# Token-phase projection start-up, weight staging order, and the per-token norm factor broadcast through DRAM

A Trainium2 kernel in Tile, reviewed for correctness before it was run.

## The reference

~~~python
import math
import jax, jax.numpy as jnp
from jax import lax
import numpy as np
D_MODEL = 1024
BATCH = 1
SEQ = 4096
DEPTH = 1
DEC_BATCH = 1
DEC_SEQ = 32
PAST_LEN = 1024
CHUNK = 64
Q_BLOCK = 128
MIX_WIDTH = D_MODEL
ATTN_WIDTH = MIX_WIDTH // 2
POOL_WIDTH = MIX_WIDTH - ATTN_WIDTH
N_HEADS = 4
HEAD_DIM = ATTN_WIDTH // (2 * N_HEADS)
ROT_DIM = HEAD_DIM // 4
ROPE_THETA = 500000.0
POOL_WINDOWS = (2, 4, 8, 16)
N_POOL_GROUPS = len(POOL_WINDOWS)
POOL_GC = POOL_WIDTH // N_POOL_GROUPS
POOL_HIST = max(POOL_WINDOWS) - 1
IN_WIDTH = 4 * ATTN_WIDTH + 2 * POOL_WIDTH
NORM_EPS = 1e-6
SUBLN_EPS = 1e-5
NEG_INF = -1e30
kernel_name = "hybrid_diffattn_pool_stream_step"
def rmsnorm(x, g, eps=NORM_EPS):
    xf = x.astype(jnp.float32)
    y = xf * lax.rsqrt(jnp.mean(xf * xf, axis=-1, keepdims=True) + eps) * g.astype(jnp.float32)
    return y.astype(x.dtype)
def rope(x, pos):
    inv = ROPE_THETA ** (-jnp.arange(0, ROT_DIM, 2, dtype=jnp.float32) / ROT_DIM)
    ang = pos.astype(jnp.float32)[:, None] * inv[None, :]
    cos = jnp.cos(ang)[None, :, None, None, :]
    sin = jnp.sin(ang)[None, :, None, None, :]
    xf = x.astype(jnp.float32)
    a = xf[..., :ROT_DIM // 2]
    b = xf[..., ROT_DIM // 2:ROT_DIM]
    out = jnp.concatenate([a * cos - b * sin, b * cos + a * sin, xf[..., ROT_DIM:]], axis=-1)
    return out.astype(x.dtype)
def _diff_attn_block(qb, qpos_b, k, v, kpos, lam):
    s = jnp.einsum('bqhjd,bkhjd->bhjqk', qb.astype(jnp.float32), k.astype(jnp.float32)) * (HEAD_DIM ** -0.5)
    mask = (kpos[None, :] // CHUNK) <= (qpos_b[:, None] // CHUNK)
    s = jnp.where(mask[None, None, None], s, NEG_INF)
    p = jax.nn.softmax(s, axis=-1)
    a = p[:, :, 0] - lam * p[:, :, 1]
    return jnp.einsum('bhqk,bkhe->bqhe', a, v.astype(jnp.float32))
def diff_attention(q, k, v, qpos, kpos, lam):
    B, S = q.shape[0], q.shape[1]
    if S > Q_BLOCK and S % Q_BLOCK == 0:
        nb = S // Q_BLOCK
        qb = q.reshape(B, nb, Q_BLOCK, N_HEADS, 2, HEAD_DIM).transpose(1, 0, 2, 3, 4, 5)
        pb = qpos.reshape(nb, Q_BLOCK)
        ob = lax.map(lambda args: _diff_attn_block(args[0], args[1], k, v, kpos, lam), (qb, pb))
        return ob.transpose(1, 0, 2, 3, 4).reshape(B, S, N_HEADS, 2 * HEAD_DIM)
    return _diff_attn_block(q, qpos, k, v, kpos, lam)
def pool_mix(u, hist, pos, w_pool, pool_scale):
    B, S, C = u.shape
    uf = u.astype(jnp.float32)
    z = jnp.concatenate([hist.astype(jnp.float32), uf], axis=1)
    c = jnp.concatenate([jnp.zeros((B, 1, C), jnp.float32), jnp.cumsum(z, axis=1)], axis=1)
    end = c[:, POOL_HIST + 1:POOL_HIST + 1 + S]
    means = []
    for g, w in enumerate(POOL_WINDOWS):
        lo, hi = g * POOL_GC, (g + 1) * POOL_GC
        start = c[:, POOL_HIST + 1 - w:POOL_HIST + 1 - w + S, lo:hi]
        cnt = jnp.minimum(pos + 1, w).astype(jnp.float32)[None, :, None]
        means.append((end[..., lo:hi] - start) / cnt)
    m = jnp.concatenate(means, axis=-1) - uf
    m = jnp.einsum('bsgc,gcd->bsgd', m.reshape(B, S, N_POOL_GROUPS, POOL_GC),
                   w_pool.astype(jnp.float32)).reshape(B, S, C)
    return (m * pool_scale.astype(jnp.float32)).astype(u.dtype)
def hybrid_layer(x, pos, k_hist, v_hist, kpos_all, pool_hist, norm_g, w_in, lq1, lk1, lq2, lk2,
                 subln_g, w_pool, pool_scale, w_out, lam_init):
    B, S, _ = x.shape
    h = rmsnorm(x, norm_g)
    proj = jnp.einsum('bsd,de->bse', h, w_in)
    q, k, v, ga, u, gp = jnp.split(proj, [ATTN_WIDTH, 2 * ATTN_WIDTH, 3 * ATTN_WIDTH,
                                          4 * ATTN_WIDTH, 4 * ATTN_WIDTH + POOL_WIDTH], axis=-1)
    q = rope(q.reshape(B, S, N_HEADS, 2, HEAD_DIM), pos)
    k = rope(k.reshape(B, S, N_HEADS, 2, HEAD_DIM), pos)
    k_rows = k.reshape(B, S, N_HEADS, 2 * HEAD_DIM)
    v_rows = v.reshape(B, S, N_HEADS, 2 * HEAD_DIM)
    k_all = jnp.concatenate([k_hist, k_rows], axis=1)
    v_all = jnp.concatenate([v_hist, v_rows], axis=1)
    Lk = k_all.shape[1]
    lam = (jnp.exp(jnp.sum(lq1.astype(jnp.float32) * lk1.astype(jnp.float32)))
           - jnp.exp(jnp.sum(lq2.astype(jnp.float32) * lk2.astype(jnp.float32))) + lam_init)
    o = diff_attention(q, k_all.reshape(B, Lk, N_HEADS, 2, HEAD_DIM), v_all, pos, kpos_all, lam)
    o = rmsnorm(o, subln_g, SUBLN_EPS) * (1.0 - lam_init)
    a_out = o.reshape(B, S, ATTN_WIDTH).astype(x.dtype) * jax.nn.silu(ga)
    p_out = pool_mix(u, pool_hist, pos, w_pool, pool_scale) * jax.nn.silu(gp)
    y = x + jnp.einsum('bse,ed->bsd', jnp.concatenate([a_out, p_out], axis=-1), w_out)
    new_pool = jnp.concatenate([pool_hist.astype(u.dtype), u], axis=1)[:, -POOL_HIST:]
    return y, k_rows, v_rows, new_pool
def setup_inputs(seed: int = 0) -> dict:
    key = jax.random.key(seed)
    ks = jax.random.split(key, 18)
    nrm = jax.random.normal
    f32 = jnp.float32
    return {
        "x_prompt": nrm(ks[0], (BATCH, SEQ, D_MODEL), f32),
        "x_sample": nrm(ks[1], (DEC_BATCH, DEC_SEQ, D_MODEL), f32),
        "cache_k": nrm(ks[2], (DEPTH, DEC_BATCH, PAST_LEN, N_HEADS, 2 * HEAD_DIM), f32),
        "cache_v": nrm(ks[3], (DEPTH, DEC_BATCH, PAST_LEN, N_HEADS, 2 * HEAD_DIM), f32),
        "state_pool": nrm(ks[4], (DEPTH, DEC_BATCH, POOL_HIST, POOL_WIDTH), f32),
        "norm_g": 1.0 + 0.05 * nrm(ks[5], (DEPTH, D_MODEL), f32),
        "w_in": nrm(ks[6], (DEPTH, D_MODEL, IN_WIDTH), f32) * D_MODEL ** -0.5,
        "lambda_q1": 0.1 * nrm(ks[7], (DEPTH, HEAD_DIM), f32),
        "lambda_k1": 0.1 * nrm(ks[8], (DEPTH, HEAD_DIM), f32),
        "lambda_q2": 0.1 * nrm(ks[9], (DEPTH, HEAD_DIM), f32),
        "lambda_k2": 0.1 * nrm(ks[10], (DEPTH, HEAD_DIM), f32),
        "subln_g": 1.0 + 0.05 * nrm(ks[11], (DEPTH, 2 * HEAD_DIM), f32),
        "w_pool": nrm(ks[12], (DEPTH, N_POOL_GROUPS, POOL_GC, POOL_GC), f32) * POOL_GC ** -0.5,
        "pool_scale": 1.0 + 0.05 * nrm(ks[13], (DEPTH, POOL_WIDTH), f32),
        "w_out": nrm(ks[14], (DEPTH, MIX_WIDTH, D_MODEL), f32) * MIX_WIDTH ** -0.5,
        "final_g": 1.0 + 0.05 * nrm(ks[15], (D_MODEL,), f32),
    }
def reference(x_prompt, x_sample, cache_k, cache_v, state_pool, norm_g, w_in, lambda_q1, lambda_k1,
              lambda_q2, lambda_k2, subln_g, w_pool, pool_scale, w_out, final_g):
    B, S, _ = x_prompt.shape
    DB, DS, _ = x_sample.shape
    L = cache_k.shape[2]
    pos_p = jnp.arange(S, dtype=jnp.int32)
    pos_s = L + jnp.arange(DS, dtype=jnp.int32)
    kpos_s = jnp.concatenate([jnp.arange(L, dtype=jnp.int32), pos_s])
    xp, xs = x_prompt, x_sample
    kp_l, vp_l, pp_l, ks_l, vs_l, ps_l = [], [], [], [], [], []
    for l in range(DEPTH):
        lam_init = 0.8 - 0.6 * math.exp(-0.3 * l)
        shared = (norm_g[l], w_in[l], lambda_q1[l], lambda_k1[l], lambda_q2[l], lambda_k2[l],
                  subln_g[l], w_pool[l], pool_scale[l], w_out[l], lam_init)
        empty_kv = jnp.zeros((B, 0, N_HEADS, 2 * HEAD_DIM), xp.dtype)
        zero_pool = jnp.zeros((B, POOL_HIST, POOL_WIDTH), xp.dtype)
        xp, kp, vp, pp = hybrid_layer(xp, pos_p, empty_kv, empty_kv, pos_p, zero_pool, *shared)
        xs, kn, vn, pn = hybrid_layer(xs, pos_s, cache_k[l], cache_v[l], kpos_s, state_pool[l], *shared)
        kp_l.append(kp); vp_l.append(vp); pp_l.append(pp)
        ks_l.append(kn); vs_l.append(vn); ps_l.append(pn)
    y_prompt = rmsnorm(xp, final_g)
    y_sample = rmsnorm(xs, final_g)
    k_prompt = jnp.stack(kp_l, axis=0)
    v_prompt = jnp.stack(vp_l, axis=0)
    pool_prompt = jnp.stack(pp_l, axis=0)
    k_sample = jnp.stack(ks_l, axis=0)
    v_sample = jnp.stack(vs_l, axis=0)
    pool_sample = jnp.stack(ps_l, axis=0)
    return (y_prompt, y_sample, k_prompt, v_prompt, pool_prompt, k_sample, v_sample, pool_sample)
_drawn_inputs = setup_inputs
def setup_inputs(seed=0):
    import zlib
    import numpy as np
    out = dict(_drawn_inputs(seed))
    spreads = {}
    factors = {'lambda_q1': 26.296,
     'lambda_k1': 40.864,
     'lambda_q2': 32.935,
     'lambda_k2': 50.616,
     'subln_g': 3.386,
     'pool_scale': 3.444}
    for name, (base, spread) in spreads.items():
        noise = np.random.default_rng([zlib.crc32(name.encode()), seed]).standard_normal(out[name].shape)
        drawn = base * np.exp(spread * noise) if base else spread * noise
        out[name] = __import__('jax').numpy.asarray(drawn.astype(out[name].dtype))
    for name, factor in factors.items():
        out[name] = (out[name] * factor).astype(out[name].dtype)
    return out
~~~

## The kernel before

This version passed the check below.

Parts that the change does not touch are left out, as marked.

~~~python
import math
from contextlib import ExitStack
import numpy as np
import concourse.bacc as bacc
import concourse.bass as bass
import concourse.tile as tile
from concourse import mybir
from concourse.bass_utils import run_bass_kernel_spmd
F32 = mybir.dt.float32
F32R = mybir.dt.float32r
BF16 = mybir.dt.bfloat16
AF = mybir.ActivationFunctionType
ALU = mybir.AluOpType
AX = mybir.AxisListType
PSUM = bass.MemoryType.PSUM
DRAM = bass.MemoryType.DRAM
P = 128
D = 1024
NK = D // P
SEQ = 4096
DEC = 32
PAST = 1024
TOK = SEQ + DEC
NB = SEQ // P
NH = 4
HIST = 15
LAM_INIT = 0.2
WINDOWS = (2, 4, 8, 16)
SHRINK = 2.0 ** -20
CLIP = 2.0 ** 64
NEG = -1e30
SAMPLE_AT = 40
LAG = 6
FILL = 1.25
UNIT = 2
LAST = [7, 6, 31, 30, 5, 4, 29, 28, 3, 2, 27, 26, 1, 0, 25, 24, 23, 22, 8, 9, 21, 20, 19, 18, 17, 16, 15, 14, 13, 12, 11, 10]
FIRST = [7, 6, 5, 4, 15, 14, 13, 12, 31, 30, 0, 1, 29, 28, 2, 3, 27, 26, 25, 24, 23, 22, 8, 9, 21, 20, 10, 11, 19, 18, 17, 16]
FILL0 = 1.6
FV = 1.5
KG = (1,3,5)
PACE = [2,4,6]
AFTER = {1: 12, 2: 15}
CSA = 7
N0 = 8
KEEP = 10
ORDER = [7, 6, 5, 4, 31, 30, 0, 1, 29, 28, 2, 3, 27, 26, 25, 24, 23, 22, 8, 9, 21, 20, 10, 11, 19, 18, 17, 16, 15, 14, 13, 12]
def attention_chunks(nk):
    full, rem = divmod(nk, 1024)
    out = []
    if rem:
        pad, pieces = 0, [max(rem, 256)]
        if rem == 640:
            pad, pieces = 128, [384, 256]
        elif rem > 512:
            pieces = [512, rem - 512]
        out.append((full * 1024, rem, pad, pieces))
    for g in range(full):
        out.append((g * 1024, 1024, 0, [512, 512]))
    return out
def encoder(tc, a, o):
    nc = tc.nc
    V, S, G, T = nc.vector, nc.scalar, nc.gpsimd, nc.tensor
    dma = nc.sync.dma_start
    rdma = nc.gpsimd.dma_start
    with ExitStack() as es:
        def pool(name, bufs, **kw):
            return es.enter_context(tc.tile_pool(name=name, bufs=bufs, reuse_waits="tile", **kw))
        const = pool("const", 1)
        big = pool("big", 1)
        mid = pool("mid", 16)
        st = pool("st", 4)
        sm = pool("sm", 8)
        tiny = pool("tiny", 5)
        dram = pool("dram", 1, space=DRAM)
        q_scr = dram.tile([NH, 2, 2, 64, TOK], F32R, name="q_scr")
        k_scr = dram.tile([NH, 2, 2, 64, TOK], F32R, name="k_scr")
        v_scr = dram.tile([NH, P, NB + 1, P], F32, name="v_scr")
        g_scr = dram.tile([4, P, TOK], F32, name="g_scr")
        gp_scr = dram.tile([2, 4, P, TOK], F32R, name="gp_scr")
        x_scr = dram.tile([TOK, D], F32, name="x_scr")
        w_scr = dram.tile([2, P, 8, D], F32R, name="w_scr")
        o_scr = dram.tile([TOK, NH * P], F32, name="o_scr")
        def m_tile(shape, dt=F32, name="m"):
            return mid.tile(shape, dt, tag="m", name=name)
        def b_tile(i, shape, name="b"):
            return big.tile(shape, F32R, tag=f"big{i}", name=name)
        def s_tile(shape, dt=F32, name="s"):
            return sm.tile(shape, dt, tag="s", name=name)
        def t_tile(shape, name):
            return tiny.tile(shape, F32, name=name)
        def split(hi, lo, src):
            S.copy(hi, src)
            V.tensor_sub(lo, src, hi)
        def mm3(ps, lh, ll, rh, rl, first, last):
            T.matmul(ps, lh, rh, start=first, stop=False)
            T.matmul(ps, lh, rl, start=False, stop=False)
            T.matmul(ps, ll, rh, start=False, stop=last)
        one = pool("one", 1, space=PSUM)
        two = pool("two", 3, space=PSUM)
        def p2_tile(name):
            return two.tile([P, 1024], F32, tag="two", name=name)
        def p1_tile(tag, name):
            return one.tile([P, 512], F32, tag=tag, name=name)
        latest, stages = [None], []
        def pace(t, after):
            G.tensor_copy(t, after)
        def load_w(src, cols, scale, slot):
            width = sum(c1 - c0 for c0, c1 in cols)
            w = []
            for k in range(NK):
                if k % 2 == 0:
                    t = b_tile(slot + k // 2, [P, 2, 2, 768], "w")
                w.append((t[:, k % 2, 0], t[:, k % 2, 1]))
                stg = m_tile([P, 768], name="wst")
                stages.append(stg)
                x = 0
                for c0, c1 in cols:
                    dma(stg[:, x:x + c1 - c0], src[k * P:(k + 1) * P, c0:c1])
                    x += c1 - c0
                hi, lo = w[k][0][:, :width], w[k][1][:, :width]
                S.activation(hi, stg[:, :width], AF.Copy, scale=scale[:, k:k + 1])
                V.scalar_tensor_tensor(lo, stg[:, :width], scale[:, k:k + 1], hi.bitcast(F32),
                                       op0=ALU.mult, op1=ALU.subtract)
            return w
        gcol = const.tile([P, NK], F32, name="gcol")
        dma(gcol, a["gcol"])
        ident = const.tile([P, P], F32, name="ident")
        early = ExitStack()
        econst = early.enter_context(tc.tile_pool(name="econst", bufs=1, reuse_waits="tile"))
        etiny = early.enter_context(tc.tile_pool(name="etiny", bufs=2, reuse_waits="tile"))
        cs = econst.tile([P, NB + 1, 2, 8], F32, name="cs")
        ones = const.tile([P, P], F32, name="ones")
        rx = const.tile([P, NB + 1], F32, name="rx")
        rxq = const.tile([P, NB + 1], F32, name="rxq")
        ss = const.tile([P, NB + 1], F32, name="ss")
        sqs = const.tile([P, NB + 1, NH], F32, name="sqs")
        sink = const.tile([P, P], BF16, name="sink")
        def square(out, src, m, x, h):
            S.activation(out[:m], src, AF.Square, scale=SHRINK, accum_out=sqs[:m, x, h:h + 1])
        lamv = const.tile([P, 1], F32, name="lamv")
        shift = const.tile([P, 1], F32, name="shift")
        def lam_in():
            lv = s_tile([P, 4, 64], name="lv")
            dma(lv, a["lam"])
            lpr = s_tile([P, 2, 64], name="lpr")
            V.tensor_mul(lpr, lv[:, 0::2, :], lv[:, 1::2, :])
            lsum = t_tile([P, 2], "lsum")
            V.tensor_reduce(lsum, lpr, axis=AX.X, op=ALU.add)
            lexp = t_tile([P, 2], "lexp")
            S.activation(lexp, lsum, AF.Exp)
            V.tensor_sub(lamv, lexp[:, 1:2], lexp[:, 0:1])
            V.tensor_scalar_add(lamv, lamv, -LAM_INIT)
            labs = t_tile([P, 1], "labs")
            V.tensor_reduce(labs, lamv, axis=AX.X, op=ALU.max, apply_absolute_value=True)
            V.tensor_scalar(shift, labs, 2.0 ** 60, -60.0 * math.log(2.0), op0=ALU.is_gt, op1=ALU.mult)
        def token_phase():
            pieces = [(0, 0, 512, 0, 0), (0, 512, 768, 1, 0), (1, 0, 256, 1, 256), (1, 256, 768, 2, 0)]
            def block_in(b):
                t0, m = b * P, (P if b < NB else DEC)
                xt = st.tile([P, NK, P], F32, tag="st", name="xt")
                if b in AFTER:
                    pace(xt[0:1, 0, 0:1], stages[AFTER[b]][0:1, 0:1])
                dma(xt[:, :, :m], a["xT"][:, t0:t0 + m].rearrange("(k p) t -> p k t", p=P))
                src = xt[:, :, :m]
                xh = m_tile([P, NK, P], F32R, name="xh")
                xl = m_tile([P, NK, P], F32R, name="xl")
                split(xh[:, :, :m], xl[:, :, :m], src)
                return [b, t0, m, xh, xl, None, [None] * 3]
            def norms(blk):
                b, t0, m = blk[:3]
                xn = m_tile([P, D], name="xn")
                dma(xn[:m], a["xn"][t0:t0 + m, :])
                junk = s_tile([P, D], BF16, name="junk")
                S.activation(junk[:m], xn[:m], AF.Square, accum_out=ss[:m, b:b + 1])
                V.tensor_scalar(ss[:m, b:b + 1], ss[:m, b:b + 1], 1.0 / D, 1e-6, op0=ALU.mult, op1=ALU.add)
                V.reciprocal(ss[:m, b:b + 1], ss[:m, b:b + 1])
                S.activation(rx[:m, b:b + 1], ss[:m, b:b + 1], AF.Sqrt)
                V.tensor_scalar_mul(rxq[:m, b:b + 1], rx[:m, b:b + 1], 0.125)
                blk[5] = m_tile([P, D], name="qk")
            def accumulate(blk, ws, i, k):
                b, t0, m, xh, xl, qk, banks = blk
                wi, c0, c1, kind, x = pieces[i]
                if banks[kind] is None:
                    banks[kind] = p2_tile("ps")[:, 0:512]
                mm3(banks[kind][:m, x:x + c1 - c0], xh[:, k, :m], xl[:, k, :m], ws[wi][k][0][:, c0:c1],
                    ws[wi][k][1][:, c0:c1], k == 0, k == NK - 1)
            def project(blk, ws, i):
                for k in range(NK):
                    accumulate(blk, ws, i, k)
            def evacuate(blk, kind):
                b, t0, m, xh, xl, qk, banks = blk
                ps = banks[kind]
                if kind == 0:
                    V.tensor_scalar_mul(qk[:m, 0:512], ps[:m], rxq[:m, b:b + 1])
                elif kind == 1:
                    S.activation(qk[:m, 512:1024], ps[:m], AF.Copy, scale=rx[:m, b:b + 1])
                else:
                    v = s_tile([P, 512], name="v")
                    S.activation(v[:m], ps[:m], AF.Copy, scale=rx[:m, b:b + 1])
                    dma(o["v_prompt"][t0:t0 + m, :] if b < NB else o["v_sample"], v[:m])
                    dma(v_scr[:, :m, b].rearrange("h t e -> t h e"), v[:m].rearrange("t (h e) -> t h e", h=NH))
            def rotate(blk):
                b, t0, m, xh, xl, qk, banks = blk
                ab = qk[:m].rearrange("t (g d) -> t g d", d=64)[:, :, 0:16].rearrange("t g (z f) -> t g z f", z=2)
                rc = s_tile([P, 16, 2, 8], name="rc")
                rs = s_tile([P, 16, 2, 8], name="rs")
                bc = lambda i: cs[:m, b, i].unsqueeze(1).unsqueeze(1).to_broadcast([m, 16, 2, 8])
                G.tensor_mul(rc[:m], ab, bc(0))
                G.tensor_mul(rs[:m], ab, bc(1))
                G.tensor_sub(ab[:, :, 0], rc[:m, :, 0], rs[:m, :, 1])
                G.tensor_add(ab[:, :, 1], rc[:m, :, 1], rs[:m, :, 0])
                dma(o["k_prompt"][t0:t0 + m, :] if b < NB else o["k_sample"], qk[:m, 512:1024])
            def transposes(blk):
                b, t0, m, xh, xl, qk, banks = blk
                for i, scr in ((0, q_scr), (1, k_scr)):
                    tp = p1_tile("tp" if i == 0 else "av", "tp").rearrange("p (h t) -> p h t", h=NH)
                    for h in range(NH):
                        T.transpose(tp[:, h, :m], qk[:m, i * 512 + h * P:i * 512 + (h + 1) * P], ident[:m, :m])
                    hi = s_tile([P, NH, P], F32R, name="hi")
                    lo = s_tile([P, NH, P], F32R, name="lo")
                    split(hi[:, :, :m], lo[:, :, :m], tp[:, :, :m])
                    for l, t in ((0, hi), (1, lo)):
                        dma(scr[:, l, :, :, t0:t0 + m].rearrange("h j d t -> (j d) h t").bitcast(F32),
                            t[:, :, :m].bitcast(F32))
            blk = block_in(0)
            ws = [load_w(a["w_in"], [(0, 768)], gcol, 0)]
            norms(blk)
            for t in (cs[0:1, 0, 0, 0:1], ident[0:1, 0:1]):
                pace(t, stages[CSA][0:1, 0:1])
            dma(cs, a["cossin"])
            dma(ident, a["ident"])
            V.memset(ones, 1.0)
            ws.append(load_w(a["w_in"], [(768, 1536)], gcol, 4))
            for k in range(NK):
                accumulate(blk, ws, 0, k)
                accumulate(blk, ws, 1, k)
            evacuate(blk, 0)
            nxt = block_in(1)
            for k in range(NK):
                accumulate(blk, ws, 2, k)
                accumulate(blk, ws, 3, k)
            evacuate(blk, 1)
            rotate(blk)
            evacuate(blk, 2)
            norms(nxt)
            for b in range(1, NB - 1):
                last, blk = blk, nxt
                project(blk, ws, 0)
                evacuate(blk, 0)
                transposes(last)
                nxt = block_in(b + 1)
                project(blk, ws, 1)
                project(blk, ws, 2)
                evacuate(blk, 1)
                rotate(blk)
                norms(nxt)
                project(blk, ws, 3)
                evacuate(blk, 2)
            lam_in()
            tail = [nxt]
            tail.append(block_in(NB))
            norms(tail[-1])
            for i, t in enumerate(tail):
                project(t, ws, 0)
                evacuate(t, 0)
                if i == 0:
                    transposes(blk)
                project(t, ws, 1)
            ws2 = [load_w(a["w_in"], [(1536, 2048), (2048, 2176), (2560, 2688)], gcol, 0)]
            next(channel)
            for t in tail:
                project(t, ws, 2)
                evacuate(t, 1)
                rotate(t)
                project(t, ws, 3)
                evacuate(t, 2)
            for t in tail:
                transposes(t)
            ws2.append(load_w(a["w_in"], [(2176, 2560), (2688, 3072)], gcol, 4))
            return ws2
        def channel_phase():
            wph = econst.tile([P, 4, P], F32R, name="wph")
            wpl = econst.tile([P, 4, P], F32R, name="wpl")
            wps = s_tile([P, 4, P], name="wps")
            dma(wps, a["w_pool"].rearrange("g c d -> c g d"))
            split(wph, wpl, wps)
            icnt = econst.tile([P, 4, 16], F32, name="icnt")
            dma(icnt, a["icnt"])
            hist = econst.tile([P, 4, 16], F32, name="hist")
            G.memset(hist, 0.0)
            shist = econst.tile([P, 4, 16], F32, name="shist")
            G.memset(shist, 0.0)
            dma(shist[:, :, 1:16], a["spT"].rearrange("(g p) t -> p g t", p=P))
            spans = [(i * 512, 512) for i in range(7)] + [(3584, 256), (3840, 288)]
            def span_in(t0, n):
                bc = s_tile([P, 512], name="bc")
                bps = p1_tile("av", "bps")
                for i in range((n + P - 1) // P):
                    m = min(P, n - i * P)
                    b = t0 // P + i
                    dg = etiny.tile([P, P], F32, name="dg")
                    V.tensor_scalar_mul(dg[:m, :m], ident[:m, :m], rx[:m, b:b + 1])
                    T.matmul(bps[:, i * P:i * P + m], ones[:m, :], dg[:m, :m], start=True, stop=True)
                S.copy(bc[:, :n], bps[:, :n])
                xh, xl = [], []
                per = 1024 // n
                for k0 in range(0, NK, per):
                    kn = min(per, NK - k0)
                    xt, h_, l_ = [p.tile([P, 1024], d, tag=g, name="x")[:, :kn * n].rearrange("p (k t) -> p k t", k=kn)
                                  for p, d, g in ((st, F32, "st"), (mid, F32R, "m"), (mid, F32R, "m"))]
                    dma(xt, a["xT"][k0 * P:(k0 + kn) * P, t0:t0 + n].rearrange("(k p) t -> p k t", p=P))
                    split(h_, l_, xt)
                    xh += [h_[:, k] for k in range(kn)]
                    xl += [l_[:, k] for k in range(kn)]
                return t0, n, bc, xh, xl
            def channels(ws, sp, wi, i):
                t0, n, bc, xh, xl = sp
                ps = p2_tile("ps")
                w = ws[wi]
                for k in range(NK):
                    mm3(ps[:, :n], w[k][0][:, i * P:(i + 1) * P], w[k][1][:, i * P:(i + 1) * P],
                        xh[k][:, :n], xl[k][:, :n], k == 0, k == NK - 1)
                return ps
            def gate(sp, ps):
                t0, n, bc, xh, xl = sp
                z = s_tile([P, 512], name="z")
                V.tensor_mul(z[:, :n], ps[:, :n], bc[:, :n])
                t = s_tile([P, 512], name="t")
                S.activation(t[:, :n], z[:, :n], AF.Tanh, scale=0.5)
                V.scalar_tensor_tensor(z[:, :n], t[:, :n], 1.0, z[:, :n], op0=ALU.add, op1=ALU.mult)
                return z
            def windows(sp, ps, i):
                t0, n, bc, xh, xl = sp
                npr = min(n, SEQ - t0)
                h_ = s_tile([P, 512], F32R, name="mh")
                l_ = s_tile([P, 512], F32R, name="ml")
                segs = [(0, npr, hist)] + ([(npr, n, shist)] if n > npr else [])
                for c0, c1, pre in segs:
                    w = c1 - c0
                    u = s_tile([P, 528], name="u")
                    V.tensor_copy(u[:, 0:16], pre[:, i])
                    V.tensor_mul(u[:, 16:16 + w], ps[:, c0:c1], bc[:, c0:c1])
                    if pre is hist:
                        V.tensor_copy(hist[:, i], u[:, w:w + 16])
                    if t0 + n == TOK:
                        lt = etiny.tile([P, 16], F32, name="lt")
                        V.tensor_copy(lt, u[:, w:w + 16])
                        ends.append(("pool_prompt" if pre is hist else "pool_sample", i, lt))
                    cur = u
                    for s in range(i + 1):
                        sh, lo = 1 << s, (2 << s) - 1
                        nx = s_tile([P, 528], name="win")
                        V.tensor_add(nx[:, lo:16 + w], cur[:, lo:16 + w], cur[:, lo - sh:16 + w - sh])
                        cur = nx
                    V.scalar_tensor_tensor(u[:, 16:16 + w], cur[:, 16:16 + w], 1.0 / WINDOWS[i], u[:, 16:16 + w],
                                           op0=ALU.mult, op1=ALU.subtract) if t0 else first_mean(cur, u, w, i)
                    split(h_[:, c0:c1], l_[:, c0:c1], u[:, 16:16 + w])
                return h_, l_
            def first_mean(cur, u, w, i):
# ... lines 360 to 362 left out
            def pool_out(sp, i, mean, g):
                t0, n, bc, xh, xl = sp
                h_, l_ = mean
                ps = p1_tile("tp", "mps")
                mm3(ps[:, :n], wph[:, i], wpl[:, i], h_[:, :n], l_[:, :n], True, True)
                V.tensor_mul(g[:, :n], ps[:, :n], g[:, :n])
                hi = s_tile([P, 512], F32R, name="ph")
                lo = s_tile([P, 512], F32R, name="pl")
                S.copy(hi[:, :n], g[:, :n])
                G.tensor_sub(lo[:, :n], g[:, :n], hi[:, :n])
                latest[0] = lo
                dma(gp_scr[0, i, :, t0:t0 + n].bitcast(F32), hi[:, :n].bitcast(F32))
                dma(gp_scr[1, i, :, t0:t0 + n].bitcast(F32), lo[:, :n].bitcast(F32))
                while ends:
                    key, i, lt = ends.pop(0)
                    lps = p1_tile("av", "lps")
                    T.transpose(lps[:16, 0:P], lt, ident)
                    ls = etiny.tile([16, P], F32, name="ls")
                    S.copy(ls, lps[:16, 0:P])
                    dma(o[key][:, i * P:(i + 1) * P], ls[1:16, :])
            ends = []
            order = [("a", 0, 0), ("a", 0, 1), ("a", 0, 2), ("a", 0, 3), ("u", 0, 4), ("p", 0, 5),
                     ("u", 1, 2), ("p", 1, 5), ("u", 1, 1), ("p", 1, 4), ("u", 1, 0), ("p", 1, 3)]
            later, groups, means = [], {}, {}
            nxt = span_in(*spans[0])
            ws = yield
            def channel(sp, x):
                kind, wi, i = order[x]
                ps = channels(ws, sp, wi, i)
                if len(later) > 1 or (later and kind in "au"):
                    pool_out(*later.pop(0))
                if kind == "a":
                    g = gate(sp, ps)
                    dma(g_scr[i, :, sp[0]:sp[0] + sp[1]], g[:, :sp[1]])
                elif kind == "u":
                    groups[sp[0]] = i + 1 if wi else 0
                    means[sp[0]] = windows(sp, ps, groups[sp[0]])
                else:
                    later.append((sp, groups[sp[0]], means[sp[0]], gate(sp, ps)))
                return sp[1] * 24 / 2400.0
            gout = econst.tile([P, 8], F32, name="gout")
# ... lines 404 to 408 left out
            def out_weights(k, n):
                r = slice(n * 512, (n + 1) * 512)
                stg, hi, lo = s_tile([P, 512], name="wst"), s_tile([P, 512], F32R, name="wh"), s_tile([P, 512], F32R, name="wl")
                dma(stg, a["w_out"][k * P:(k + 1) * P, r])
                S.activation(hi, stg, AF.Copy, scale=gout[:, k:k + 1])
                V.scalar_tensor_tensor(lo, stg, gout[:, k:k + 1], hi.bitcast(F32), op0=ALU.mult, op1=ALU.subtract)
                for l, t in ((0, hi), (1, lo)):
                    dma(w_scr[k // 4, :, k % 4 * 2 + l, r].bitcast(F32), t.bitcast(F32))
            for si in range(len(spans) - 2):
                sp = nxt
                for x in range(12):
                    channel(sp, x)
                    if x % 4 == 1 and 1 <= si <= 6 and (si - 1) * 3 + x // 4 < 16:
                        out_weights(*divmod((si - 1) * 3 + x // 4, 2))
                    if x == 3:
                        nxt = span_in(*spans[si + 1])
            sps = [nxt, span_in(*spans[-1])]
            for sp in sps:
                for x in range(6):
# ... lines 428 to 435 left out
        def attention_phase(first, filler, weights_in):
            class Row:
                def __init__(self, chunks, finish):
# ... lines 439 to 442 left out
                    self.ref = t_tile([P, 2], "ref")
                    self.p = [[None] * self.ng for _ in range(2)]
                    self.scaled = set()
                    G.memset(self.d, 1.0)
                def soft(self, j, g, sc, w):
                    nm, last, ref = self.nm, g == self.ng - 1, self.ref[:, j:j + 1]
                    if last and g > 1:
                        V.tensor_reduce(ref, nm[:, j, :g], axis=AX.X, op=ALU.min)
                    bias = nm[:, j, g:g + 1]
                    V.tensor_reduce(ref if self.ng == 1 and j else bias, sc, axis=AX.X, op=ALU.max, negate=True)
                    if last:
                        before = ref if g > 1 else nm[:, j, 0:1]
                        if j == 0:
                            V.scalar_tensor_tensor(ref, bias, before, shift, op0=ALU.min, op1=ALU.add)
                        elif g:
                            V.tensor_tensor(ref, bias, before, op=ALU.min)
                        bias = ref
                    p = self.p[j][g] = m_tile([P, 1024], name="p")
                    S.activation(p[:, :w], sc, AF.Exp, bias=bias, accum_out=self.l[:, j, g:g + 1])
                    if last and g:
                        S.activation(self.d[:, j, :g], nm[:, j, :g], AF.Exp, bias=ref, scale=-1.0)
                def stats(self):
                    ng, nm, d, l = self.ng, self.nm, self.d, self.l
                    self.inv = t_tile([P, 2], "inv")
                    self.c = t_tile([P, ng], "c")
                    if ng > 1:
# ... lines 469 to 473 left out
                        V.tensor_mul(base, tot[:, 0:1], lamv)
                        V.scalar_tensor_tensor(self.c, d[:, 1], self.inv[:, 1:2], base.to_broadcast([P, ng]),
                                               op0=ALU.mult, op1=ALU.mult)
                    else:
                        V.reciprocal(self.inv, l[:, :, 0])
                        V.scalar_tensor_tensor(self.c, l[:, 0], self.inv[:, 1:2], lamv, op0=ALU.mult, op1=ALU.mult)
                def rescale(self, g):
                    if g < self.ng - 1 and g not in self.scaled:
                        self.scaled.add(g)
                        p = self.p[0][g][:, :self.chunks[g][1]]
                        S.activation(p, p, AF.Copy, scale=self.d[:, 0, g:g + 1])
                def combine(self, g, w):
                    self.rescale(g)
                    p1, p2 = self.p[0][g], self.p[1][g]
                    V.scalar_tensor_tensor(p1[:, :w], p2[:, :w], self.c[:, g:g + 1], p1[:, :w],
                                           op0=ALU.mult, op1=ALU.add)
            def transposed(blocks):
                tp = p1_tile("tp", "tp").rearrange("p (i t) -> p i t", i=4)
                for i, blk in enumerate(blocks):
                    T.transpose(tp[:blk.shape[1], i], blk, ident)
                at = s_tile([P, 4, P], name="at")
                n, r = len(blocks), blocks[0].shape[1]
                S.copy(at[:r, :n], tp[:r, :n])
                return at
            kv = {}
            slots, spare = {}, [7]
            def load_keys(h, g, after=None):
                if h == 0:
                    slots[h, g] = (0, 4, 5, 6)[g]
                else:
                    slots[h, g] = spare.pop(0)
                t = b_tile(slots[h, g], [P, 3, 1024], "kv")
                if after is not None:
                    pace(t[0:1, :, 0:1], after[0:1, 0:1].unsqueeze(1).to_broadcast([1, 3, 1]))
                for l in range(2):
                    rdma(t[l * 64:(l + 1) * 64, 0:2], k_scr[h, l, :, :, g * 1024:(g + 1) * 1024].rearrange("j d t -> d j t"))
# ... lines 510 to 512 left out
            def load_q(h, qb):
# ... lines 514 to 516 left out
                qt = st.tile([P, 2, 2, 256], F32R, tag="st", name="qt")
# ... lines 518 to 521 left out
            class PromptRow(Row):
                def __init__(self, h, qb):
                    super().__init__(attention_chunks((qb + 1) * P), None)
                    self.h, self.qb = h, qb
                    self.masked = 0 if (qb + 1) % 8 else self.ng - 1
                    self.av, self.blk = None, 0
                def tiles(self):
                    return [(j, g) for g in range(self.ng) for j in range(2)]
                def tile(self, j, g):
                    k0, w, pad, pieces = self.chunks[g]
                    qt = qts[self.h, self.qb // 2]
                    q0 = (self.qb % 2) * P
                    sc = p2_tile("sc")
                    off = pad
                    keys = kv[self.h, k0 // 1024][:, j]
                    kk = k0 % 1024
                    for pw in pieces:
                        for x in range(2):
                            T.matmul(sc[:, off:off + pw], qt[:, x, j, q0:q0 + P], keys[:, kk:kk + pw],
                                     start=x == 0, stop=x == 1)
                        off += pw
                        kk += pw
                    if k0 + w == (self.qb + 1) * P and g == self.masked:
                        V.memset(sc[0:64, pad + w - 64:pad + w], NEG)
                    self.soft(j, g, sc[:, pad:pad + w], w)
                def value(self, kb):
                    return kv[self.h, kb // 8][:, 2, kb % 8 * P:kb % 8 * P + P].bitcast(F32)
                def groups(self):
                    out = []
                    for g in [self.ng - 1] + list(range(self.ng - 1)):
                        n = self.chunks[g][1] // P
                        out += [(g, x, min(4, n - x)) for x in range(0, n, 4)]
                    return out
                def transpose(self, g, x, n):
# ... lines 556 to 558 left out
                def apply(self, g, x, n):
                    if self.av is None:
                        self.av = p1_tile("av", "av")
                    for i in range(n):
                        kb = self.chunks[g][0] // P + x + i
                        T.matmul(self.av[:, 0:P], self.at[:, i], self.value(kb), start=self.blk == 0,
                                 stop=self.blk == self.qb)
                        self.blk += 1
                    if self.blk > self.qb:
                        ot = tiny.tile([P, P], F32, name="ot", bufs=3)
                        V.tensor_scalar(ot, self.av[:, 0:P], self.inv[:, 0:1], CLIP, op0=ALU.mult, op1=ALU.min)
                        V.tensor_scalar_max(ot, ot, -CLIP)
                        dma(o_scr[self.qb * P:(self.qb + 1) * P, self.h * P:(self.h + 1) * P], ot)
                        squares.append([3, ot, LAST.index(self.qb), self.h])
            class SampleRow(Row):
                def __init__(self):
                    super().__init__([(0, PAST, 0, None), (PAST, DEC, 0, None)], None)
                    self.av, self.h, self.qb = None, -1, -1
                    self.ks = []
                    self.qz = [m_tile([P, NH, 2, P], F32R, name="qz") for _ in range(2)]
                    self.kn = s_tile([P, NH, 2, DEC], F32R, name="kn")
                    qs = s_tile([P, NH, 2, 2, DEC], name="qs")
                    ksm = s_tile([P, NH, 2, DEC], name="ksm")
                    for half in range(2):
                        r = slice(half * 64, (half + 1) * 64)
                        for h in range(NH):
                            dma(qs[r, h].rearrange("d l j t -> d (l j) t"),
                                q_scr[h, :, :, :, SEQ:TOK].rearrange("l j d t -> d (l j) t").bitcast(F32))
                            dma(ksm[r, h], k_scr[h, half, :, :, SEQ:TOK].rearrange("j d t -> d j t").bitcast(F32))
                    V.tensor_copy(self.kn, ksm)
                    for j in range(2):
# ... lines 590 to 592 left out
                def keys(self, i):
                    j, h = divmod(i, NH)
                    kc = m_tile([P, PAST], name="kc")
                    for half in range(2):
                        dma(kc[half * 64:(half + 1) * 64, :], a["ckT"][h, j * 64:(j + 1) * 64, :])
                    ks = m_tile([P, PAST], F32R, name="ks")
                    S.copy(ks, kc)
                    V.tensor_sub(ks[64:128], kc[64:128], ks[64:128])
                    self.ks.append(ks)
# ... lines 602 to 623 left out
                def apply(self, g, x, n):
# ... lines 625 to 635 left out
                    if g == 1:
                        ot = tiny.tile([P, P], F32, name="ot", bufs=3)
# ... lines 638 to 644 left out
            def step(tile=None):
                for s in squares:
                    s[0] -= 1
                while squares and (squares[0][0] < 0 or not (waiting or flight)):
                    _, ot, x, h = squares.pop(0)
                    square(sink, ot, P, x, h)
                due = waiting and (tile is None or waiting[0][0] <= clock[0])
                if due:
                    _, row, grp = waiting.pop(0)
# ... lines 654 to 658 left out
                if tile is not None:
                    row_t, j, g = tile
                    row_t.tile(j, g)
# ... lines 662 to 732 left out
            while waiting or flight or squares:
                step()
                buffers(len(rows))
        def out_weights(half, slots, tiles, after=None):
            for i in slots:
                x = len(tiles)
# ... lines 739 to 748 left out
        class PoolPart:
# ... lines 750 to 762 left out
            def load(self):
                b = self.seq.pop(0)
                t0, m = b * P, (P if b < NB else DEC)
                hl = st.tile([P, 2, 4, P], F32R, tag="st", name="hl")
                rdma(hl[:, :, :, :m].rearrange("p l c t -> p (l c) t"),
                     gp_scr[:, :, :, t0:t0 + m].rearrange("l c p t -> p (l c) t"))
                xn = self.xw.tile([P, D], F32, tag="x", name="xn")
# ... lines 770 to 787 left out
        def output_phase():
            wo, seq, fgs = [], LAST + [NB], [None]
            def weights_in(slots):
                tiles = []
                out_weights(0, slots, tiles)
                wo.extend(out_parts(tiles))
            def heads_in(x):
# ... lines 795 to 800 left out
                return x, t0, m, on, gt
            def norms(x0, x1, m=P):
                sq, rr = sqs[:m, x0:x1], fgs[1][:m, x0:x1]
                V.tensor_scalar(rr, sq, 2.0 ** 100, P * 1e-5 * SHRINK ** 2, op0=ALU.min, op1=ALU.add)
# ... lines 805 to 815 left out
            def mixed(x, t0, m, on, gt):
# ... lines 817 to 820 left out
                hl = st.tile([P, 2, 4, P], F32R, tag="st", name="hl")
# ... lines 822 to 919 left out
OUTS = {
# ... lines 921 to 929 left out
def kernel(**inputs):
    nc = bacc.Bacc("TRN2", target_bir_lowering=False, num_devices=1)
    arrays = {k: np.ascontiguousarray(v, dtype=np.float32) for k, v in layout(inputs).items()}
    a = {k: nc.dram_tensor(k, v.shape, F32, kind="ExternalInput").ap() for k, v in arrays.items()}
    o = {k: nc.dram_tensor(k, s[0], F32, kind="ExternalOutput").ap() for k, s in OUTS.items()}
# ... lines 935 to 939 left out
~~~

## The change

The token phase now loads the q, k and v weights as three 512-column groups and runs the first two token blocks together against each group as it arrives, so the tensor engine has twice the work per loaded weight. `load_w` is split into `load` and `convert`, so the channel weights can be fetched early in the tail and converted once the old weight slots are free. The row factor `rx` is written to a DRAM scratch row and read back with a broadcast DMA. This replaces the diagonal matmul against `ones` and the PSUM copy in `span_in`.

~~~diff
--- before.py
+++ after.py
@@ -38,10 +38,8 @@
 FILL0 = 1.6
 FV = 1.5
 KG = (1,3,5)
 PACE = [2,4,6]
-AFTER = {1: 12, 2: 15}
-CSA = 7
 N0 = 8
 KEEP = 10
 ORDER = [7, 6, 5, 4, 31, 30, 0, 1, 29, 28, 2, 3, 27, 26, 25, 24, 23, 22, 8, 9, 21, 20, 10, 11, 19, 18, 17, 16, 15, 14, 13, 12]
 def attention_chunks(nk):
@@ -73,8 +71,9 @@
         tiny = pool("tiny", 5)
         dram = pool("dram", 1, space=DRAM)
         q_scr = dram.tile([NH, 2, 2, 64, TOK], F32R, name="q_scr")
         k_scr = dram.tile([NH, 2, 2, 64, TOK], F32R, name="k_scr")
+        rx_scr = dram.tile([1, TOK], F32, name="rx_scr")
         v_scr = dram.tile([NH, P, NB + 1, P], F32, name="v_scr")
         g_scr = dram.tile([4, P, TOK], F32, name="g_scr")
         gp_scr = dram.tile([2, 4, P, TOK], F32R, name="gp_scr")
         x_scr = dram.tile([TOK, D], F32, name="x_scr")
@@ -100,37 +99,37 @@
         def p2_tile(name):
             return two.tile([P, 1024], F32, tag="two", name=name)
         def p1_tile(tag, name):
             return one.tile([P, 512], F32, tag=tag, name=name)
-        latest, stages = [None], []
+        latest = [None]
         def pace(t, after):
             G.tensor_copy(t, after)
         def load_w(src, cols, scale, slot):
             width = sum(c1 - c0 for c0, c1 in cols)
-            w = []
-            for k in range(NK):
+            w, stg = [None] * NK, [None] * NK
+            def load(k):
+                stg[k] = m_tile([P, 768], name="wst")
+                x = 0
+                for c0, c1 in cols:
+                    dma(stg[k][:, x:x + c1 - c0], src[k * P:(k + 1) * P, c0:c1])
+                    x += c1 - c0
+            def convert(k):
                 if k % 2 == 0:
                     t = b_tile(slot + k // 2, [P, 2, 2, 768], "w")
-                w.append((t[:, k % 2, 0], t[:, k % 2, 1]))
-                stg = m_tile([P, 768], name="wst")
-                stages.append(stg)
-                x = 0
-                for c0, c1 in cols:
-                    dma(stg[:, x:x + c1 - c0], src[k * P:(k + 1) * P, c0:c1])
-                    x += c1 - c0
+                    for x in range(2):
+                        w[k + x] = (t[:, x, 0], t[:, x, 1])
                 hi, lo = w[k][0][:, :width], w[k][1][:, :width]
-                S.activation(hi, stg[:, :width], AF.Copy, scale=scale[:, k:k + 1])
-                V.scalar_tensor_tensor(lo, stg[:, :width], scale[:, k:k + 1], hi.bitcast(F32),
+                S.activation(hi, stg[k][:, :width], AF.Copy, scale=scale[:, k:k + 1])
+                V.scalar_tensor_tensor(lo, stg[k][:, :width], scale[:, k:k + 1], hi.bitcast(F32),
                                        op0=ALU.mult, op1=ALU.subtract)
-            return w
+            return w, load, convert
         gcol = const.tile([P, NK], F32, name="gcol")
         dma(gcol, a["gcol"])
         ident = const.tile([P, P], F32, name="ident")
         early = ExitStack()
         econst = early.enter_context(tc.tile_pool(name="econst", bufs=1, reuse_waits="tile"))
         etiny = early.enter_context(tc.tile_pool(name="etiny", bufs=2, reuse_waits="tile"))
         cs = econst.tile([P, NB + 1, 2, 8], F32, name="cs")
-        ones = const.tile([P, P], F32, name="ones")
         rx = const.tile([P, NB + 1], F32, name="rx")
         rxq = const.tile([P, NB + 1], F32, name="rxq")
         ss = const.tile([P, NB + 1], F32, name="ss")
         sqs = const.tile([P, NB + 1, NH], F32, name="sqs")
@@ -153,14 +152,23 @@
             labs = t_tile([P, 1], "labs")
             V.tensor_reduce(labs, lamv, axis=AX.X, op=ALU.max, apply_absolute_value=True)
             V.tensor_scalar(shift, labs, 2.0 ** 60, -60.0 * math.log(2.0), op0=ALU.is_gt, op1=ALU.mult)
         def token_phase():
-            pieces = [(0, 0, 512, 0, 0), (0, 512, 768, 1, 0), (1, 0, 256, 1, 256), (1, 256, 768, 2, 0)]
+            w = [[None] * NK for _ in range(3)]
+            slots = {}
+            def load_piece(kind, k):
+                e = kind * NK + k
+                if e // 3 not in slots:
+                    slots[e // 3] = b_tile(e // 3, [P, 3, 2, 512], "w")
+                hi, lo = slots[e // 3][:, e % 3, 0], slots[e // 3][:, e % 3, 1]
+                w[kind][k] = (hi, lo)
+                stg = m_tile([P, 512], name="wst")
+                dma(stg, a["w_in"][k * P:(k + 1) * P, kind * 512:(kind + 1) * 512])
+                S.activation(hi, stg, AF.Copy, scale=gcol[:, k:k + 1])
+                V.scalar_tensor_tensor(lo, stg, gcol[:, k:k + 1], hi.bitcast(F32), op0=ALU.mult, op1=ALU.subtract)
             def block_in(b):
                 t0, m = b * P, (P if b < NB else DEC)
                 xt = st.tile([P, NK, P], F32, tag="st", name="xt")
-                if b in AFTER:
-                    pace(xt[0:1, 0, 0:1], stages[AFTER[b]][0:1, 0:1])
                 dma(xt[:, :, :m], a["xT"][:, t0:t0 + m].rearrange("(k p) t -> p k t", p=P))
                 src = xt[:, :, :m]
                 xh = m_tile([P, NK, P], F32R, name="xh")
                 xl = m_tile([P, NK, P], F32R, name="xl")
@@ -176,23 +184,22 @@
                 V.reciprocal(ss[:m, b:b + 1], ss[:m, b:b + 1])
                 S.activation(rx[:m, b:b + 1], ss[:m, b:b + 1], AF.Sqrt)
                 V.tensor_scalar_mul(rxq[:m, b:b + 1], rx[:m, b:b + 1], 0.125)
                 blk[5] = m_tile([P, D], name="qk")
-            def accumulate(blk, ws, i, k):
+            def accumulate(blk, kind, k):
                 b, t0, m, xh, xl, qk, banks = blk
-                wi, c0, c1, kind, x = pieces[i]
                 if banks[kind] is None:
                     banks[kind] = p2_tile("ps")[:, 0:512]
-                mm3(banks[kind][:m, x:x + c1 - c0], xh[:, k, :m], xl[:, k, :m], ws[wi][k][0][:, c0:c1],
-                    ws[wi][k][1][:, c0:c1], k == 0, k == NK - 1)
-            def project(blk, ws, i):
+                mm3(banks[kind][:m], xh[:, k, :m], xl[:, k, :m], w[kind][k][0], w[kind][k][1], k == 0, k == NK - 1)
+            def project(blk, kind):
                 for k in range(NK):
-                    accumulate(blk, ws, i, k)
+                    accumulate(blk, kind, k)
             def evacuate(blk, kind):
                 b, t0, m, xh, xl, qk, banks = blk
                 ps = banks[kind]
                 if kind == 0:
                     V.tensor_scalar_mul(qk[:m, 0:512], ps[:m], rxq[:m, b:b + 1])
+                    dma(rx_scr[0:1, t0:t0 + m].rearrange("o t -> t o"), rx[:m, b:b + 1])
                 elif kind == 1:
                     S.activation(qk[:m, 512:1024], ps[:m], AF.Copy, scale=rx[:m, b:b + 1])
                 else:
                     v = s_tile([P, 512], name="v")
@@ -221,64 +228,81 @@
                     split(hi[:, :, :m], lo[:, :, :m], tp[:, :, :m])
                     for l, t in ((0, hi), (1, lo)):
                         dma(scr[:, l, :, :, t0:t0 + m].rearrange("h j d t -> (j d) h t").bitcast(F32),
                             t[:, :, :m].bitcast(F32))
-            blk = block_in(0)
-            ws = [load_w(a["w_in"], [(0, 768)], gcol, 0)]
-            norms(blk)
-            for t in (cs[0:1, 0, 0, 0:1], ident[0:1, 0:1]):
-                pace(t, stages[CSA][0:1, 0:1])
-            dma(cs, a["cossin"])
-            dma(ident, a["ident"])
-            V.memset(ones, 1.0)
-            ws.append(load_w(a["w_in"], [(768, 1536)], gcol, 4))
-            for k in range(NK):
-                accumulate(blk, ws, 0, k)
-                accumulate(blk, ws, 1, k)
-            evacuate(blk, 0)
-            nxt = block_in(1)
-            for k in range(NK):
-                accumulate(blk, ws, 2, k)
-                accumulate(blk, ws, 3, k)
-            evacuate(blk, 1)
-            rotate(blk)
-            evacuate(blk, 2)
-            norms(nxt)
-            for b in range(1, NB - 1):
+            two_first = [block_in(0)]
+            for kind in range(3):
+                pair = p2_tile("ps")
+                for k in range(NK):
+                    load_piece(kind, k)
+                    if kind == 0 and k == 1:
+                        two_first.append(block_in(1))
+                if kind == 0:
+                    for t in two_first:
+                        norms(t)
+                    dma(cs, a["cossin"])
+                    dma(ident, a["ident"])
+                for i, t in enumerate(two_first):
+                    t[6][kind] = pair[:, i * 512:i * 512 + 512]
+                for k in range(NK):
+                    for t in two_first:
+                        accumulate(t, kind, k)
+                for t in two_first:
+                    evacuate(t, kind)
+                    if kind == 1:
+                        rotate(t)
+                if kind == 0:
+                    nxt = block_in(2)
+                if kind == 1:
+                    norms(nxt)
+            blk = two_first[1]
+            for b in range(2, NB - 1):
                 last, blk = blk, nxt
-                project(blk, ws, 0)
+                project(blk, 0)
                 evacuate(blk, 0)
+                if b == 2:
+                    transposes(two_first[0])
                 transposes(last)
                 nxt = block_in(b + 1)
-                project(blk, ws, 1)
-                project(blk, ws, 2)
+                project(blk, 1)
                 evacuate(blk, 1)
                 rotate(blk)
                 norms(nxt)
-                project(blk, ws, 3)
+                project(blk, 2)
                 evacuate(blk, 2)
             lam_in()
             tail = [nxt]
             tail.append(block_in(NB))
             norms(tail[-1])
+            w2, load2, convert2 = load_w(a["w_in"], [(1536, 2048), (2048, 2176), (2560, 2688)], gcol, 0)
+            for k in range(4):
+                load2(k)
             for i, t in enumerate(tail):
-                project(t, ws, 0)
+                project(t, 0)
                 evacuate(t, 0)
                 if i == 0:
                     transposes(blk)
-                project(t, ws, 1)
-            ws2 = [load_w(a["w_in"], [(1536, 2048), (2048, 2176), (2560, 2688)], gcol, 0)]
+            for k in range(4):
+                convert2(k)
+            for k in range(4, NK):
+                load2(k)
+            for t in tail:
+                project(t, 1)
+                evacuate(t, 1)
+                rotate(t)
+            for k in range(4, NK):
+                convert2(k)
             next(channel)
             for t in tail:
-                project(t, ws, 2)
-                evacuate(t, 1)
-                rotate(t)
-                project(t, ws, 3)
+                project(t, 2)
                 evacuate(t, 2)
             for t in tail:
                 transposes(t)
-            ws2.append(load_w(a["w_in"], [(2176, 2560), (2688, 3072)], gcol, 4))
-            return ws2
+            w3, load3, convert3 = load_w(a["w_in"], [(2176, 2560), (2688, 3072)], gcol, 4)
+            for k in range(NK):
+                load3(k)
+                convert3(k)
+            return [w2, w3]
         def channel_phase():
             wph = econst.tile([P, 4, P], F32R, name="wph")
             wpl = econst.tile([P, 4, P], F32R, name="wpl")
             wps = s_tile([P, 4, P], name="wps")
@@ -293,16 +317,9 @@
             dma(shist[:, :, 1:16], a["spT"].rearrange("(g p) t -> p g t", p=P))
             spans = [(i * 512, 512) for i in range(7)] + [(3584, 256), (3840, 288)]
             def span_in(t0, n):
                 bc = s_tile([P, 512], name="bc")
-                bps = p1_tile("av", "bps")
-                for i in range((n + P - 1) // P):
-                    m = min(P, n - i * P)
-                    b = t0 // P + i
-                    dg = etiny.tile([P, P], F32, name="dg")
-                    V.tensor_scalar_mul(dg[:m, :m], ident[:m, :m], rx[:m, b:b + 1])
-                    T.matmul(bps[:, i * P:i * P + m], ones[:m, :], dg[:m, :m], start=True, stop=True)
-                S.copy(bc[:, :n], bps[:, :n])
+                dma(bc[:, :n], rx_scr[0:1, t0:t0 + n].to_broadcast([P, n]))
                 xh, xl = [], []
                 per = 1024 // n
                 for k0 in range(0, NK, per):
                     kn = min(per, NK - k0)
~~~

## The check

The check is the build for the chip, then a run in the instruction-level simulator with its race detector on. The run must end, and the outputs must be finite and agree with the reference within bounds. The ways it can end:

A. it passes
B. a data race: two accesses to the same memory (SBUF, PSUM or DRAM) that nothing orders, a PSUM bank conflict among them
C. a semaphore race: a wait that different increments can meet, or an increment or clear that is not ordered with a wait and can change what the wait sees
D. deadlock or hang: instructions wait on each other for ever, whether the build finds the cycle, the simulator stops, or the run times out
E. NaN or inf turns up in an output or on the way
F. wrong values: finite, but they differ from the reference by more than the check allows
G. a read of memory that was never written or still holds another tile's data, or an access out of bounds
H. the build refuses the kernel: no space, an operand or instruction that the hardware rules do not allow, or a check of the builder such as low-precision accumulation
I. the chip stops the program with an error

## The review, before the run

**`rx_scr` round trip (new DRAM buffer).**
- The writer is `dma(rx_scr[0:1, t0:t0 + m].rearrange("o t -> t o"), rx[:m, b:b + 1])`, once per block inside `evacuate(blk, 0)`. The reader is `rx_scr[0:1, t0:t0 + n].to_broadcast([P, n])`.
- All 33 blocks pass through `evacuate(..., 0)`: 0 and 1 in the paired loop, 2 to 30 in the main loop, 31 and 32 in the tail. Both tail calls precede `next(channel)`, which issues the first `span_in`.
- The last span (3840, 288) needs blocks 30, 31 and 32, and block 32 writes 4096 to 4127. Every byte read was therefore written earlier in code order. `rx_scr` is a pool tile like `k_scr`, so Tile orders the read after the writes.
- Each `rx` column is set in `norms` before its `evacuate` and never rewritten.
- Shapes agree: [m, 1] to [m, 1] and [P, n] to [P, n]. The write is 128 four-byte runs, slow but far below the descriptor limit. Its last dim has step TOK and count 1; a strict contiguity check in the builder could object.
- The value equals what the diagonal matmul gave, without that matmul's arithmetic.

**Weight slots `big0` to `big7` (one buffer each).**
- `e = kind * NK + k` runs 0 to 23, three entries per tile, so eight tiles. [P,3,2,512] and [P,2,2,768] are both 12 KiB per partition.
- Tile 2 mixes kind 0 k 6, 7 with kind 1 k 0. Tile 5 mixes kind 1 k 7 with kind 2 k 0, 1.
- `convert2(0..3)` takes big0 and big1, which hold kind 0 k 0 to 5. Their last reads are both tail `project(t, 0)` calls, which come first.
- `convert2(4..7)` takes big2 and big3, which hold the rest of kind 0 and kind 1 k 0 to 3. It comes after both `project(t, 1)`.
- `w3` takes big4 to big7 after both `project(t, 2)`. In these handovers no new tile is written ahead of an old tile's last reader, so they make no slot cycle.
- `convert` fills `w[k]` and `w[k+1]` on even k and is called in rising order.

**`mid`, 16 slots.**
- Start-up holds at most six tiles for blocks 0 and 1, three for block 2, and transient staging.
- The tail holds qk30, xh/xl of 31 and 32, four staging tiles, then qk31: ten. qk30 is freed before qk32 is written.
- After `next(channel)`, six tail tiles plus eight span tiles make 14. All fit in code order, so no deadlock.

**PSUM.**
- `pair` is two banks. Block i uses `pair[:, i * 512:i * 512 + 512]`, one whole bank, so the interleaved start flags cannot clear each other's bits.
- `banks[kind]` is set before `accumulate`. One `two` tile is live at a time, of three.
- `tp` and `av` have one buffer each. The two `transposes` calls at b == 2 run in turn.

**Order of uses.**
- `norms` sets `blk[5]` before `evacuate` for blocks 0, 1 and 2.
- `cs` is loaded in kind 0 and used by `rotate` in kind 1. `ident` is loaded before the first `transposes`.
- Blocks 0 and 1 are transposed at b == 2, blocks 2 to 29 as `last`, then 30, 31 and 32. None is missed or repeated.

**Values.** Columns `kind*512` match q, k, v. `mm3` operand order is unchanged. The list `[w2, w3]` keeps the layout `channels` indexes.

**Removed names.** `ones`, `stages`, `AFTER` and `CSA` have no remaining visible use. The removed `pace` calls only delayed DMAs. Some lines are not shown, so a leftover use of `ones` cannot be fully excluded.

**Least trust:** the `rx_scr` write with its transposed one-element rows, as a matter of builder acceptance rather than ordering.

Chances: A 0.70, B 0.04, C 0.01, D 0.06, E 0.01, F 0.04, G 0.03, H 0.10, I 0.01.

Forecast: A.

## The result

The version passed the check. It also gave the right result on a Trainium2 chip.

## Why

The run passed, and the code accounts for it. No run with a part left out is shown, so each hypothetical fault below is reasoned from the code and not run.

**The `rx` row through DRAM.** The only writer of `rx_scr` is `dma(rx_scr[0:1, t0:t0 + m].rearrange("o t -> t o"), rx[:m, b:b + 1])`, and it sits inside `evacuate` under `kind == 0`.
- Blocks 0 and 1 reach it from the paired loop, blocks 2 to 30 from the main loop, and 31 and 32 from the tail, so all 4128 entries are written.
- The reader is `dma(bc[:, :n], rx_scr[0:1, t0:t0 + n].to_broadcast([P, n]))`. The first span, read at `next(channel)`, needs blocks 0 to 3. The last span needs 30, 31 and 32.
- `rx_scr` is a `dram.tile`, so the dependency tracking orders each read after the writes it overlaps.
- Putting the write in the main loop instead of in `evacuate` would have skipped blocks 0, 1, 31 and 32. The simulator fills unwritten memory with NaN, so the spans that cover those tokens would have read it.

**Two accumulations interleaved over k.** The loop alternates blocks 0 and 1 at each k, so two accumulation groups are open together. They are kept apart by `t[6][kind] = pair[:, i * 512:i * 512 + 512]`: 512 fp32 columns are 2 KiB, exactly one bank per block. A start flag clears written-bits over its whole bank in the 32-partition quadrants the matmul writes, here all four, as the Trainium skill's page on PSUM states. Two groups in one bank would have made block 1's start at k = 0 wipe block 0's bits. Block 0's next product would then have replaced its partial sum instead of adding to it.

**Weight slots handed over in the tail.** Each `big` tag has one buffer. With `e = kind * NK + k` and three entries per tile, the contents are:
- `big0` and `big1` hold q for k 0 to 5.
- `big2` holds q for k 6 and 7 and k-weights for k 0. `big3` holds k-weights for k 1 to 3.
- `big4` to `big7` hold the remaining k-weights and all of v.

`convert2(0..3)` writes `big0` and `big1` after both `project(t, 0)` calls. `convert2(4..7)` writes `big2` and `big3` after both `project(t, 1)` calls. `convert3` writes `big4` to `big7` after both `project(t, 2)` calls.

The split into `load` and `convert` lets the fetch start before the old slots are free: early loads only fill `mid` staging. Converting k 4 to 7 along with 0 to 3 would have put a new `big2` tile ahead of the `project(t, 1)` that still reads the old one. That write has to wait until both `project(t, 1)` calls, later in the code, have read the old tile, so the order would have rested on the scheduler moving them ahead of it. A slot deadlock is the risk there, and that variant was not built.

**Staging in `mid`.** In the tail, ten tiles are held at once, plus the short-lived `xn` of block 32. After `next(channel)` the count is six tail tiles plus eight from the first span, 14 of 16. The second group of four staging loads follows the first group's conversions.

**Bookkeeping.** `blk = two_first[1]` makes block 1 the first `last`, and `if b == 2` transposes block 0, so every block is transposed once. Both w tile shapes, `[P, 3, 2, 512]` and `[P, 2, 2, 768]`, take 12 KiB per partition.

**Not settled.** The evidence does not show whether the change made the kernel faster. It does not give the error margins of the pass either.

## On a chip

A simulator pass alone leaves open whether the broadcast read of `rx_scr` sees landed data on silicon: the Trainium skill's page "DMA: Bandwidth & Descriptors" says a shared queue or engine does not order two DMAs, and only the first one's full completion count does. Here the dependency on the `dram.tile` supplies that wait, and the chip run came out right. That is the one chip result shown, and it does not by itself cover every timing.

## The review in hindsight

The forecast of A was right. Two steps decided it.

The first was listing what each `big` tile holds, including the mixed ones ("Tile 2 mixes kind 0 k 6, 7 with kind 1 k 0"), and setting each `convert` call against the last `project` that reads those entries. The second was following `evacuate(blk, 0)` through the paired loop, the main loop and the tail, which showed every token of `rx_scr` written.

The bank argument for `pair` was also the right one: one full bank per block.

One count is slightly loose. The tail total of ten `mid` tiles leaves out block 32's `xn`, which can still be held when the staging loads start; eleven of 16 changes nothing.

The 0.10 on H rested mainly on the `rx_scr` write with one-element rows. The build accepted that access pattern.

## What to carry to other kernels

When weights are regrouped into tiles that straddle two stages of work, list which stage reads each tile, and place every overwrite after the last reader of the whole tile. When two accumulations are interleaved, check that each has a PSUM bank to itself, because a start flag clears written-bits over the whole bank in every 32-partition quadrant its matmul writes. When a value moves from on-chip compute to a DRAM round trip, count that every index a reader touches is written on every path, including special first and last iterations.
